# A change to a kernel

A Trainium2 kernel in raw Bass. Each change is traced through the code before it is run; then its result is given, and at the end why.

## The inputs

From the reference program:

~~~python
D_MODEL = 1024
BATCH = 1
SEQ = 512
DEPTH = 2
DEC_BATCH = 8
DEC_SEQ = 1
PAST_LEN = 2048
PAGE_SIZE = 128
N_MIXERS = 2
N_HEADS = 8
QK_NOPE_DIM = 128
QK_ROPE_DIM = 64
QK_HEAD_DIM = QK_NOPE_DIM + QK_ROPE_DIM
V_HEAD_DIM = 128
Q_LORA_RANK = D_MODEL // 2
KV_LORA_RANK = D_MODEL // 4
ROPE_THETA = 10000.0
CONV_WIDTH = 3
D_FF = 2816
EPS = 1e-6
Q_BLOCK = 128
ATTN_SCALE = QK_HEAD_DIM ** -0.5
kernel_name = "hybrid_mla_shortconv_macaron_step"
_drawn_inputs = setup_inputs
def setup_inputs(seed: int = 0) -> dict:
    key = jax.random.key(seed)
    ks = iter(jax.random.split(key, 40))
    f32 = jnp.float32
    def w(shape, fan_in):
        return jax.random.normal(next(ks), shape, f32) * (fan_in ** -0.5)
    def gain(shape):
        return 1.0 + 0.05 * jax.random.normal(next(ks), shape, f32)
    n_pages = PAST_LEN // PAGE_SIZE
    n_used = DEC_BATCH * n_pages
    n_pool = (n_used * 5) // 4
    x_prompt = jax.random.normal(next(ks), (BATCH, SEQ, D_MODEL), f32)
    x_sample = jax.random.normal(next(ks), (DEC_BATCH, DEC_SEQ, D_MODEL), f32)
    cache_latent = jax.random.normal(next(ks), (n_pool, PAGE_SIZE, KV_LORA_RANK), f32)
    cache_krope = jax.random.normal(next(ks), (n_pool, PAGE_SIZE, QK_ROPE_DIM), f32)
    state_conv = jax.random.normal(next(ks), (DEC_BATCH, CONV_WIDTH - 1, D_MODEL), f32)
    page_table = jax.random.permutation(next(ks), n_pool)[:n_used].reshape(DEC_BATCH, n_pages).astype(jnp.int32)
    return {
        "x_prompt": x_prompt, "x_sample": x_sample,
        "cache_latent": cache_latent, "cache_krope": cache_krope, "state_conv": state_conv,
        "page_table": page_table,
        "norm_ffn1": gain((DEPTH, D_MODEL)),
        "w_ffn1_gate": w((DEPTH, D_MODEL, D_FF), D_MODEL),
        "w_ffn1_up": w((DEPTH, D_MODEL, D_FF), D_MODEL),
        "w_ffn1_down": w((DEPTH, D_FF, D_MODEL), D_FF),
        "norm_mix": gain((DEPTH, D_MODEL)),
        "norm_ffn2": gain((DEPTH, D_MODEL)),
        "w_ffn2_gate": w((DEPTH, D_MODEL, D_FF), D_MODEL),
        "w_ffn2_up": w((DEPTH, D_MODEL, D_FF), D_MODEL),
        "w_ffn2_down": w((DEPTH, D_FF, D_MODEL), D_FF),
        "w_dq": w((D_MODEL, Q_LORA_RANK), D_MODEL),
        "q_a_norm": gain((Q_LORA_RANK,)),
        "w_uq": w((Q_LORA_RANK, N_HEADS, QK_HEAD_DIM), Q_LORA_RANK),
        "w_dkv": w((D_MODEL, KV_LORA_RANK + QK_ROPE_DIM), D_MODEL),
        "kv_a_norm": gain((KV_LORA_RANK,)),
        "q_norm": gain((QK_HEAD_DIM,)),
        "k_norm": gain((QK_HEAD_DIM,)),
        "w_uk": w((KV_LORA_RANK, N_HEADS, QK_NOPE_DIM), KV_LORA_RANK),
        "w_uv": w((KV_LORA_RANK, N_HEADS, V_HEAD_DIM), KV_LORA_RANK),
        "w_o_attn": w((N_HEADS, V_HEAD_DIM, D_MODEL), N_HEADS * V_HEAD_DIM),
        "w_conv_in": w((D_MODEL, 3 * D_MODEL), D_MODEL),
        "conv_w": w((CONV_WIDTH, D_MODEL), CONV_WIDTH),
        "w_conv_out": w((D_MODEL, D_MODEL), D_MODEL),
    }
def setup_inputs(seed=0):
    import zlib
    import numpy as np
    out = dict(_drawn_inputs(seed))
    spreads = {}
    factors = {'q_a_norm': 5.504, 'q_norm': 5.68, 'k_norm': 5.401}
    for name, (base, spread) in spreads.items():
        noise = np.random.default_rng([zlib.crc32(name.encode()), seed]).standard_normal(out[name].shape)
        drawn = base * np.exp(spread * noise) if base else spread * noise
        out[name] = __import__('jax').numpy.asarray(drawn.astype(out[name].dtype))
    for name, factor in factors.items():
        out[name] = (out[name] * factor).astype(out[name].dtype)
    return out
~~~

## The kernel

This version passes the check below. Parts that the changes do not touch are left out, as marked.

~~~python
from contextlib import ExitStack
import numpy as np
import concourse.bass as bass
from concourse import mybir
F32 = mybir.dt.float32
F32R = mybir.dt.float32r
I32 = mybir.dt.int32
ALU = mybir.AluOpType
ACT = mybir.ActivationFunctionType
AX = mybir.AxisListType
P = 128
D = 1024
KD = D // P
SEQ = 512
QT = SEQ // P
DEC = 8
T = SEQ + DEC
# ... lines 18 to 20 left out
H = 8
NOPE = 128
ROPE = 64
# ... lines 24 to 39 left out
RAW = 4
UC = 1024
DOWN = (8, 8, NF - 16)
# ... lines 43 to 54 left out
class Unit:
    in_parts = ()
    def __init__(self, base, it=0, step=0):
        assert step % RAW == 0
        self.slot, self.half = base % RAW, base % 2
        self.more = (KQ - 1) * sum(1 for q in Unit.in_parts if q % RAW == self.slot and q <= base)
        self.n = base + step * it
        self.turn = base // RAW + (step // RAW) * it
class Chain:
    def __init__(self, eng, sem):
        self.eng, self.sem, self.n = eng, sem, 0
    def link(self, ins):
        self.n += 1
        ins.then_inc(self.sem, 1)
        self.eng.wait_ge(self.sem, self.n)
def build(nc, a, out, stages=("ffn0", "mla", "ffn1", "ffn2", "conv", "ffn3")):
    ctx = ExitStack()
    with ctx:
        def sb(name, shape, dt=F32, scope=ctx):
            return scope.enter_context(nc.sbuf_tensor(name, shape, dt))
        def sem(name):
# ... lines 76 to 81 stand in the diff
        ident = sb("ident", [P, P])
        ones = sb("ones", [P, P])
        gain = sb("gain", [P, 72])
        acc = sb("acc", [P, T])
        sq = sb("sq", [P, T])
# ... lines 87 to 92 stand in the diff
        latnew = sb("latnew", [DEC, CL + 1])
        mla_rows = cosr[0:KQ + 4].rearrange("p t c -> p (t c)")[:, 0:P]
        st = sb("st", [P, 11, NT])
# ... lines 96 to 98 left out
        with ExitStack() as z:
            h_hi = sb("h_hi", [P, KD * T], F32R, z)
            h_lo = sb("h_lo", [P, KD * T], F32R, z)
        with ExitStack() as z:
            with ExitStack() as y:
                sqb = sb("sqb", [P, 8, T], F32, y)
            with ExitStack() as y:
# ... lines 106 to 109 left out
        with ExitStack() as m:
# ... lines 111 to 120 left out
        with ExitStack() as m:
# ... lines 122 to 134 left out
        with ExitStack() as m:
            wuk_hi = sb("wuk_hi", [P, KC, H * NOPE + 2 * H], F32R, m)
            wuk_lo = sb("wuk_lo", [P, KC, H * NOPE + H], F32R, m)
            with ExitStack() as r:
                q_n = sb("q_n", [P, H, T], F32, r)
                q_r = sb("q_r", [P, H // 2, T], F32, r)
# ... lines 141 to 143 left out
            with ExitStack() as r:
                k_n = sb("k_n", [P, H, SEQ], F32, r)
                k_r = sb("k_r", [P, H // 2, SEQ], F32, r)
# ... lines 147 to 219 left out
        weights_in = [sem(f"weights_in{i}") for i in range(RAW)]
        unit_hi_made, unit_lo_made, unit_used = sem("unit_hi_made"), sem("unit_lo_made"), sem("unit_used")
# ... lines 222 to 235 left out
        kr_made, job_read, turned, k_post_made = (
            sem("kr_made"), sem("job_read"), sem("turned"), sem("k_post_made"))
# ... lines 238 to 243 left out
        scores_made, neg_made, exp_made, pn_made, p_turned = (
            sem("scores_made"), sem("neg_made"), sem("exp_made"), sem("pn_made"), sem("p_turned"))
# ... lines 246 to 266 left out
        stats1_made, q_stats_made, stat_copied, stat_turned, diag_made = (
            sem("stats1_made"), sem("q_stats_made"), sem("stat_copied"), sem("stat_turned"), sem("diag_made"))
# ... lines 269 to 274 stand in the diff
        cache_ones = [sem("cache_ones0"), sem("cache_ones1")]
        state_in, state_T, state_copied = sem("state_in"), sem("state_T"), sem("state_copied")
# ... lines 277 to 287 left out
        CQ, KV, UQ, UK, UV, WO = 0, 4, 8, 14, 16, 18
# ... lines 289 to 301 left out
        def load_unit(sp, un, src, n, shape):
            if not (isinstance(un.n, int) and un.n < RAW):
                sp.wait_ge(unit_lo_made, un.n - RAW + 1)
            dst = raw[:, un.slot, 0:n].rearrange("p (k c) -> p k c", k=shape)
            sp.dma_start(dst, src).then_inc(weights_in[un.slot], 16)
        def split_hi(act, un, n=UC, dst=None):
            act.wait_ge(weights_in[un.slot], 16 * (un.turn + 1 + un.more))
            if not (isinstance(un.n, int) and un.n < 2):
                act.wait_ge(unit_used, un.n - 1)
# ... lines 311 to 313 left out
            nc.scalar.copy(w_hi[:, un.half, 0:n] if dst is None else dst, src).then_inc(unit_hi_made, 1)
        def split_lo(dve, un, n=UC, dst=None):
            dve.wait_ge(unit_hi_made, un.n + 1)
            src = raw[:, un.slot, 0:n]
            if dst is None:
                nc.vector.tensor_tensor(w_lo[:, un.half, 0:n], src, w_hi[:, un.half, 0:n],
                                        ALU.subtract).then_inc(unit_lo_made, 1)
            else:
                src = src.rearrange("p (k c) -> p k c", k=KC)
                nc.vector.tensor_tensor(dst[1], src, dst[0], ALU.subtract).then_inc(unit_lo_made, 1)
# ... lines 324 to 344 left out
        def publish_dve(dve, n, k):
            dve.wait_ge(hh_made, KD * n + k + 1)
            nc.vector.scalar_tensor_tensor(out=cols(h_lo, k * T, T), in0=cols(xT, k * T, T),
                                           scalar=cols(gain, KD * GAIN[n] + k, 1), in1=cols(h_hi, k * T, T),
                                           op0=ALU.mult, op1=ALU.subtract).then_inc(h_ready, 1)
# ... lines 350 to 353 left out
            nc.vector.tensor_tensor(acc[:], acc[:], sq[:], ALU.add).then_inc(acc_done, 1)
# ... lines 355 to 360 left out
        def norm_dve(dve, n):
# ... lines 362 to 366 left out
            nc.vector.tensor_scalar(two(inv[:]), slot(3), 1.0 / D, EPS, ALU.mult, ALU.add).then_inc(ms_made, 1)
# ... lines 368 to 373 left out
        def ffn_sp(sp, i, u0):
# ... lines 375 to 386 left out
            with sp.Fori(0, 2) as it:
                for j in range(12):
                    k0 = sum(DOWN[:j % 3])
                    nk = DOWN[j % 3]
                    load_unit(sp, Unit(u0 + 2 * NF + j, it, 12),
                              dw[:, k0:k0 + nk, bass.ds((4 * it + j // 3) * P, P)], nk * P, nk)
        def ffn_pe(pe, i, u0):
            n, f0 = FFN_NORM[i], NF * FFN_AT[i]
            def gate_up(it):
                first = isinstance(it, int)
                for j in range(4):
# ... lines 398 to 409 left out
                    mm.then_inc(unit_used, 1)
# ... lines 411 to 415 left out
            with pe.Fori(0, 2) as it:
                for j in range(12):
# ... lines 418 to 429 left out
                    mm.then_inc(unit_used, 1)
        def ffn_act(act, i, u0):
            n, f0 = FFN_NORM[i], NF * FFN_AT[i]
            def gate_up(it):
                for j in range(2):
# ... lines 435 to 442 left out
                    nc.scalar.copy(cols(g_hi, (2 * it + j) * T, T), hid_t[:]).then_inc(hid_hi_made, 1)
# ... lines 444 to 459 left out
        def ffn_dve(dve, i, u0):
            n, f0 = FFN_NORM[i], NF * FFN_AT[i]
            def gate_up(it):
                for j in range(2):
# ... lines 464 to 468 left out
                    dve.wait_ge(unit_used, Unit(u0 + 2 * j, it, 4).n + 1)
                    nc.vector.tensor_tensor(two(gate_t[:]), slot(2 * j), two(inv[:]), ALU.mult).then_inc(gate_scaled, 1)
                    split_lo(dve, Unit(u0 + 2 * j + 3, it, 4))
                    dve.wait_ge(unit_used, Unit(u0 + 2 * j + 1, it, 4).n + 1)
# ... lines 473 to 479 left out
                    nc.vector.tensor_tensor(cols(g_lo, (2 * it + j) * T, T), hid_t[:],
                                            cols(g_hi, (2 * it + j) * T, T), ALU.subtract).then_inc(hid_done, 1)
# ... lines 482 to 504 left out
        def add_sp(sp, u0, w, it):
            w = w.rearrange("(k p) d -> p k d", p=P)
            for j in range(4):
                load_unit(sp, Unit(u0 + j, it, 4), w[:, :, bass.ds((4 * it + j) * P, P)], UC, KD)
        def add_pe(pe, u0, n, mh, ml, operand=None):
            with pe.Fori(0, 2) as it:
                for j in range(4):
# ... lines 512 to 518 left out
                    mm.then_inc(unit_used, 1)
        def add_act(act, u0, n, publish=True):
# ... lines 521 to 528 left out
        def add_dve(dve, u0, n, publish=True):
            with dve.Fori(0, 2) as it:
                for j in range(4):
                    split_lo(dve, Unit(u0 + j + 2, it, 4))
                    dve.wait_ge(unit_used, Unit(u0 + j, it, 4).n + 1)
                    xk = two(cols(xT, (4 * it + j) * T, T))
                    nc.vector.tensor_tensor(xk, slot(j), xk, ALU.add).then_inc(x_ready, 1)
# ... lines 536 to 550 left out
        def conv_pe(pe, u0):
# ... lines 552 to 558 left out
            for j in range(3 * KD):
# ... lines 560 to 571 left out
                mm.then_inc(unit_used, 1)
# ... lines 573 to 583 left out
        def conv_act(act, u0):
            n = CONV_NORM
            def finish_tile(m):
                act.wait_ge(u_made, m + 1)
                nc.scalar.copy(tail[:, m, 0:2], ue[:, m % 2, DEC + SEQ:]).then_inc(tail_made, 1)
                nc.scalar.copy(tail[:, m, 2:], ue[:, m % 2, 0:DEC]).then_inc(tail_made, 1)
                act.wait_ge(z_made, m + 1)
                nc.scalar.copy(z_hi[:, m * T:(m + 1) * T], cz[:]).then_inc(zh_made, 1)
# ... lines 592 to 600 left out
            nc.scalar.copy(tail_nat[:, 0:512], ps[0:2 + DEC, 0, :]).then_inc(tails_copied[0], 1)
# ... lines 602 to 605 left out
        def conv_dve(dve, u0, step):
# ... lines 607 to 611 left out
            def finish_tile(m):
                dve.wait_ge(zh_made, m + 1)
                nc.vector.tensor_tensor(z_lo[:, m * T:(m + 1) * T], cz[:], z_hi[:, m * T:(m + 1) * T],
                                        ALU.subtract).then_inc(z_ready, 1)
                dve.wait_ge(z_ready, m + 1)
            for j in range(3 * KD):
# ... lines 618 to 629 left out
                dve.wait_ge(unit_used, u0 + j + 1)
# ... lines 631 to 659 left out
        J_KT = J_V + 2 * QT
        J_END = J_KT + 3 * QT
# ... lines 662 to 667 left out
        def q_wait(eng, u0, t):
            if t % 2 == 0:
                eng.wait_ge(q_even_made, t // 2 + 1)
            else:
                eng.wait_ge(unit_used, u0 + UQ + t // 2 + 1)
        def rows_wait(eng, u0, j):
            if j < J_V:
# ... lines 675 to 677 left out
                else:
                    eng.wait_ge(unit_used, u0 + UK + g + 1)
            else:
# ... lines 681 to 683 left out
                else:
                    eng.wait_ge(unit_used, u0 + UV + g + 1)
        def mla_sp(sp, u0):
# ... lines 687 to 707 left out
            for j in range(6):
                un = Unit(u0 + UQ + j)
                src = uq[:, :, 4 * j:4 * j + 4, NOPE:] if j < 2 else uq[:, :, 2 * j - 4:2 * j - 2, 0:NOPE]
                sp.wait_ge(unit_lo_made, un.n - RAW + 1)
# ... lines 712 to 714 left out
            for g in range(2):
                load_unit(sp, Unit(u0 + UK + g), wuk_src[:, :, g * 512:(g + 1) * 512], UC, KC)
            for g in range(2):
                load_unit(sp, Unit(u0 + UV + g), wuv_src[:, :, g * 512:(g + 1) * 512], UC, KC)
# ... lines 719 to 724 left out
            def sequence(b, s, used=None):
                cache = (cache0, cache1)[s]
                for p in range(PAGES):
# ... lines 728 to 732 left out
                    sp.dma_start(cache[:, p, 0:CL], a["cache_latent"][bass.ds(page, 1)].rearrange("o p c -> p (o c)")
                                 ).then_inc(cache_in[s][p // 4], 16)
# ... lines 735 to 744 stand in the diff
                for s in range(2):
                    sequence(2 * it + s, s, 2 * it + s - 1)
            add_sp(sp, u0 + WO, wo, 1)
        def rows_product(dst, hi, lo, wh, wl, start, stop):
            nc.tensor.matmul(dst, hi, wh, start=start, stop=False)
            nc.tensor.matmul(dst, hi, wl, start=False, stop=False)
            return nc.tensor.matmul(dst, lo, wh, start=False, stop=stop)
# ... lines 752 to 758 left out
        def mla_pe(pe, u0):
            n = MLA_NORM
            pe.wait_ge(x_ready, KD * n + 5)
            for m in range(KQ):
# ... lines 763 to 771 left out
                mm.then_inc(unit_used, 1)
# ... lines 773 to 780 left out
            for u in range(4):
                un = Unit(u0 + KV + u)
                pe.wait_ge(unit_lo_made, un.n + 1)
                for i in range(NT):
# ... lines 785 to 787 left out
                    for kk in range(2):
                        k = 2 * u + kk
                        c0 = k * T + col0(i)
# ... lines 791 to 793 left out
                mm.then_inc(unit_used, 1)
            def q_tile(t):
# ... lines 796 to 810 left out
                mm.then_inc(unit_used if t % 2 else q_even_made, 1)
# ... lines 812 to 855 left out
            def rows_bank(j):
# ... lines 857 to 859 left out
                else:
                    pe.wait_ge(job_read, j - 5)
# ... lines 862 to 864 left out
            for g in range(2):
                pe.wait_ge(unit_lo_made, u0 + UK + g + 1)
                for i in range(NT):
# ... lines 868 to 872 left out
                    mm.then_inc(rows_made if i < QT else unit_used, 1)
# ... lines 874 to 881 left out
            nc.tensor.transpose(ps[0:DEC, ZB, 0:P], accy[:, 0:DEC], ident[:]).then_inc(stat_turned, 1)
# ... lines 883 to 894 left out
            def v_tile(q):
# ... lines 896 to 904 left out
                mm.then_inc(rows_made if i < QT - 1 else unit_used, 1)
# ... lines 906 to 960 left out
        def absorb_dve(dve, step):
            dve.wait_ge(qa_hi_made, KC)
            for c in range(KC):
                o = Z_QA + c * H * DEC
                src = ps[:, ZB, o:o + H * DEC].rearrange("p (h b) -> p h b", h=H)
                ins = nc.vector.tensor_tensor(qa_lo[:, c].rearrange("p b h -> p h b"), src,
                                              qa_hi[:, c].rearrange("p b h -> p h b"), ALU.subtract)
            ins.then_inc(qa_made, 1)
# ... lines 969 to 972 left out
            step.link(nc.vector.tensor_tensor(qr2[0:ROPE, :, H:], qrT[:], qr2[0:ROPE, :, 0:H], ALU.subtract))
            step.link(nc.vector.memset(wuk_hi[:, :, H * NOPE + H:].bitcast(F32), 0.0))
            step.link(nc.vector.tensor_reduce(same_head[:], ident[:].rearrange("p (g r) -> p r g", g=GROUPS)[:, 0:H, :], AX.X,
                                              ALU.add))
        def prompt_pe(pe):
# ... lines 978 to 986 left out
            def turn(s):
# ... lines 988 to 992 left out
                    pe.wait_ge(pt_made, s - 1)
                for j in range(i + 1):
# ... lines 995 to 1016 stand in the diff
                    nk = (i + 1) * P
                    act.wait_ge(neg_made, s + 1)
                    if s >= 2:
# ... lines 1020 to 1025 stand in the diff
                    if e % QT == 0 and e:
                        act.wait_ge(o_made, e // QT)
                    i = e % QT
                    nc.scalar.copy(pt[:, 0:i + 1, i * P:(i + 1) * P],
                                   ps[:, 4 + e % 2, 0:(i + 1) * P].rearrange("p (j q) -> p j q", j=i + 1)).then_inc(pt_made, 1)
                if s >= 7 and (s - 7) % 4 == 0:
                    head_hi(act, (s - 7) // 4)
            head_hi(act, H - 1)
        def head_hi(act, h):
            act.wait_ge(o_made, h + 1)
            nc.scalar.copy(hv_hi[:, h, DEC:], ps[:, 6 + h % 2, :]).then_inc(o_hi_made, 1)
        def head_lo(dve, h):
# ... lines 1038 to 1049 stand in the diff
                if s >= 1:
                    e = s - 1
                    nk = (e % QT + 1) * P
                    dve.wait_ge(exp_made, e + 1)
# ... lines 1054 to 1059 stand in the diff
        SPAN = ((0, 384), (384, 384), (768, 264))
        def decode_pe(pe):
            def turn(s, t, g, it):
# ... lines 1063 to 1069 left out
                for c in range(KC):
                    nc.tensor.transpose(ps[:, o, c * P:(c + 1) * P], cache[:, t, c * P:(c + 1) * P], ident[:])
                if t % 4 == 0:
                    pe.wait_ge(kr_lo_made, 4 * (2 * it + s) + t // 4 + 1)
                nc.tensor.transpose(ps[:, o, CL:CL + P], kr_pair[:, t, :].bitcast(F32), ident[:]).then_inc(t_made, 1)
# ... lines 1075 to 1092 left out
            def pair(it, last):
                first = isinstance(it, int) and it == 0
# ... lines 1095 to 1117 left out
            def keys_at(s, t, g, w, b, prev):
                first = isinstance(g, int) and g < 2
# ... lines 1120 to 1129 left out
                for c in range(KC):
                    th, tl = latT_hi[:, t % 2, c * P:(c + 1) * P], latT_lo[:, t % 2, c * P:(c + 1) * P]
                    for q, (x, wd) in enumerate(((th, wuk_hi), (th, wuk_lo), (tl, wuk_hi))):
                        for e, (c0, nn) in enumerate(SPAN):
                            nn += H if c == 0 and q == 0 and e == 2 else 0
                            mm = nc.tensor.matmul(ps[:, o + e, 0:nn], x, wd[:, c, c0:c0 + nn],
# ... lines 1136 to 1151 left out
            for h in range(H):
                for c in range(KC):
# ... lines 1154 to 1160 stand in the diff
                    act.wait_ge(k_made, g - 1)
                o = 6 + t % 2
                nc.scalar.copy(krT[:, t % 2, :], ps[:, o, CL:CL + P]).then_inc(krt_made, 1)
                nc.scalar.copy(latT_hi[:, t % 2, :], ps[:, o, 0:CL]).then_inc(lath_made, 1)
            def squares(t, g, w):
# ... lines 1166 to 1169 left out
                for e, (c0, nn) in enumerate(SPAN):
                    nn = min(nn, H * NOPE - c0)
                    ins = nc.scalar.activation(ksq[:, t % 2, c0:c0 + nn], ps[:, o + e, 0:nn], ACT.Square)
                ins.then_inc(squares_made, 1)
# ... lines 1174 to 1185 left out
            def kr_hi(s, q, it):
                cache = (cache0, cache1)[s]
                act.wait_ge(cache_in[s][q], 128 * (it + 1))
                nc.scalar.copy(kr_pair[:, 4 * q:4 * q + 4, 0:ROPE], cache[:, 4 * q:4 * q + 4, KR:KR + ROPE]).then_inc(kr_hi_made, 1)
            def pair(it, last):
                first = isinstance(it, int) and it == 0
                for s in range(2):
                    for t in range(PAGES):
# ... lines 1194 to 1197 left out
                            kr_hi(s, t // 4 + 1, it)
                        if t == 14 and not (last and s == 1):
# ... lines 1200 to 1205 stand in the diff
            pair(0, False)
            with act.Fori(1, DEC // 2 - 1) as it:
# ... lines 1208 to 1212 left out
            nc.scalar.copy(hv_hi[:, :, 0:DEC], ps[:, 3, 0:H * DEC].rearrange("p (h b) -> p h b", h=H)).then_inc(os_hi_made, 1)
        def decode_pool(pool):
            pool.wait_ge(mx_made, 1)
            nc.gpsimd.partition_all_reduce(mxa[:], mx8[:], P, bass.bass_isa.ReduceOp.max).then_inc(mxa_made, 1)
            pool.wait_ge(s_new_read, 1)
            with pool.Fori(2, DEC + 1) as count:
# ... lines 1219 to 1225 stand in the diff
            def query(b):
                if not (isinstance(b, int) and b == 0):
# ... lines 1228 to 1234 left out
            def lo(t, g):
                dve.wait_ge(lath_made, g + 1)
                nc.vector.tensor_tensor(latT_lo[:, t % 2, :], ps[:, 6 + t % 2, 0:CL], latT_hi[:, t % 2, :],
                                        ALU.subtract).then_inc(latl_made, 1)
            def sums_of(s, t, g, w):
                o = 3 * (w % 2)
                dve.wait_ge(squares_made, g + 1)
                nc.vector.tensor_reduce(sc[:, s, t, :], ps[:, o + 2, 2 * P:2 * P + 2 * H].rearrange("p (a h) -> p h a", a=2), AX.X,
                                        ALU.add).then_inc(scores_copied, 1)
                nc.vector.tensor_reduce(kss[:, s, t, :], ksq[:, t % 2, :].rearrange("p (h d) -> p h d", h=H), AX.X,
                                        ALU.add).then_inc(kss_made, 1)
            def softmax_part(s, cnt, t, g, o=0):
                if t == 0:
                    dve.wait_ge(krq_made, cnt)
                    nc.vector.tensor_reduce(krs[:], krq[:], AX.X, ALU.add).then_inc(krs_made, 1)
                if t == 1:
                    dve.wait_ge(krs_made, cnt)
                    dve.wait_ge(kss_made, g)
                    nc.vector.tensor_tensor(kms[:], kss[:, s], krs[:].unsqueeze(2).to_broadcast([P, PAGES, H]),
                                            ALU.add).then_inc(kms_made, 1)
                    dve.wait_ge(kms_made, 2 * cnt - 1)
                    nc.vector.tensor_scalar(kms[:], kms[:], 1.0 / HD, EPS, ALU.mult, ALU.add).then_inc(kms_made, 1)
# ... lines 1257 to 1267 left out
                if t == 5:
                    dve.wait_ge(mxa_made, cnt)
                    nc.vector.tensor_tensor(sc[:, s], sc[:, s], mxa[:].unsqueeze(1).to_broadcast([P, PAGES + 1, H]),
                                            ALU.subtract).then_inc(sc_ready, 1)
# ... lines 1272 to 1284 left out
            def pair(it, last):
                first = isinstance(it, int) and it == 0
                for s in range(2):
                    b = 2 * it + s
                    for t in range(PAGES):
                        g = 2 * PAGES * it + PAGES * s + t
                        if not (last and s == 1 and t == PAGES - 1):
                            lo((t + 1) % PAGES, g + 1)
# ... lines 1293 to 1295 left out
                            kr_lo(1 - s, 0, 4 * (b + 1))
                        if not (first and s == 0):
# ... lines 1298 to 1303 stand in the diff
                dve.wait_ge(kr_hi_made, n + 1)
                nc.vector.tensor_tensor(kr_pair[:, 4 * q:4 * q + 4, ROPE:], cache[:, 4 * q:4 * q + 4, KR:KR + ROPE],
                                        kr_pair[:, 4 * q:4 * q + 4, 0:ROPE], ALU.subtract).then_inc(kr_lo_made, 1)
            kr_lo(0, 0, 0)
            lo(0, 0)
# ... lines 1309 to 1316 left out
            nc.vector.tensor_tensor(hv_lo[:, :, 0:DEC], ps[:, 3, 0:H * DEC].rearrange("p (h b) -> p h b", h=H),
                                    hv_hi[:, :, 0:DEC], ALU.subtract).then_inc(os_lo_made, 1)
        def mla_act(act, u0):
            n = MLA_NORM
            hi = lambda u, m_=UC, dst=None: split_hi(act, Unit(u0 + u), m_, dst)
# ... lines 1322 to 1325 left out
            for m in range(KQ):
                hi(m + 2, UC if m < 2 else nkv)
                if m == 0:
                    act.wait_ge(gainq_made, 1)
                act.wait_ge(unit_used, u0 + CQ + m + 1)
# ... lines 1331 to 1345 left out
            act.wait_ge(unit_used, u0 + KV + 4)
# ... lines 1347 to 1352 left out
            for t in range(12):
# ... lines 1354 to 1359 left out
                if t < 4:
                    if t >= 2:
                        act.wait_ge(swapped, t - 1)
                    nc.scalar.copy(two(qrw[:, t % 2, :]), src).then_inc(raw_copied, 1)
# ... lines 1364 to 1368 left out
                if t == 6:
                    act.wait_ge(tv_made, 2)
                    nc.scalar.copy(lt_hi[:, :, 0:DEC], ps[:, XB, 0:KC * DEC].rearrange("p (c q) -> p c q", c=KC)).then_inc(tv_hi_made, 1)
# ... lines 1372 to 1374 left out
            def keys(g, i):
# ... lines 1376 to 1386 left out
                nc.scalar.copy(sq[:, NOPE:NOPE + 1], ps[:, KB[j % 6], 0:1]).then_inc(job_read, 1)
            for i in range(NT):
                keys(0, i)
            hi(16)
            act.wait_ge(q_stats_made, 1)
            nc.scalar.copy(two(accy[:]), ps[:, XB:XB + 2, 0:HALF]).then_inc(stat_copied, 1)
# ... lines 1393 to 1395 left out
            hi(17)
            root(3, rk[:], stat8[:])
            def value(q):
                g, i = q // QT, q % QT
                rows_wait(act, u0, J_V + q)
                nc.scalar.copy(v[:, i, g * 512:(g + 1) * 512], ps[:, KB[(J_V + q) % 6], :]).then_inc(job_read, 1)
            def wuk_rows(r):
                act.wait_ge(wuk_turned, r + 1)
                nc.scalar.copy(wukT[:, 2 * r:2 * r + 2, :].rearrange("p h c -> p (h c)"), ps[:, XB, :]).then_inc(wukT_made, 1)
            act.wait_ge(row_root, 3)
            value(0)
            value(1)
# ... lines 1408 to 1414 stand in the diff
            folded = ps[:, ZB, Z_FOLD:Z_FOLD + H * DEC].rearrange("p (h b) -> p h b", h=H)
            nc.scalar.copy(qr2[:, :, 0:H].rearrange("p b h -> p h b"), folded).then_inc(qr2_hi_made, 1)
            nc.scalar.copy(qrT[:].rearrange("p b h -> p h b"), folded[0:ROPE]).then_inc(qrT_made, 1)
            value(5)
# ... lines 1419 to 1425 stand in the diff
            for c in range(KC):
                o = Z_QA + c * H * DEC
                src = ps[:, ZB, o:o + H * DEC].rearrange("p (h b) -> p h b", h=H)
                nc.scalar.copy(qa_hi[:, c].rearrange("p b h -> p h b"), src).then_inc(qa_hi_made, 1)
            act.wait_ge(rows_out, 16 * 4)
            for i in range(QT):
                for part in range(3):
                    act.wait_ge(turned, 3 * i + part + 1)
# ... lines 1434 to 1441 stand in the diff
        def mla_dve(dve, u0, step):
            n = MLA_NORM
            link = step.link
            def lo(u, m_=UC, dst=None):
                split_lo(dve, Unit(u0 + u), m_, dst)
            nkv = 2 * (CL + ROPE)
            def rec(index, dst, tmp, src, scale):
                link(nc.vector.tensor_scalar(tmp, src, scale, EPS, ALU.mult, ALU.add))
# ... lines 1450 to 1456 left out
            link(nc.vector.tensor_copy(halves(swap)[:, :, 0, :], halves(ident)[:, :, 1, :]))
            link(nc.vector.tensor_copy(halves(swap)[:, :, 1, :], halves(ident)[:, :, 0, :]))
            link(nc.vector.tensor_tensor(fold[:].rearrange("p (a c) -> p a c", a=2),
                                         ident[:, 0:ROPE].unsqueeze(1).to_broadcast([P, 2, ROPE]),
                                         ident[:, ROPE:].unsqueeze(1).to_broadcast([P, 2, ROPE]), ALU.add))
            link(nc.vector.memset(qrp[:], 0.0))
            nc.vector.memset(mq[:], 1.0).then_inc(mla_consts, 1)
            for m in range(KQ):
# ... lines 1465 to 1468 left out
                lo(m + 2, UC if m < 2 else nkv)
# ... lines 1470 to 1472 left out
                nc.vector.scalar_tensor_tensor(out=two(cq_lo[:, c]), in0=slot(m), scalar=gainq[:, m:m + 1], in1=two(cq_hi[:, c]),
                                               op0=ALU.mult, op1=ALU.subtract).then_inc(cq_made, 1)
                if m >= 1:
                    if m >= 2:
                        dve.wait_ge(accy_made, m - 1)
                    nc.vector.tensor_tensor(accy[:], accy[:], sq[:], ALU.add).then_inc(accy_made, 1)
            dve.wait_ge(accy_made, KQ - 1)
            link(nc.vector.tensor_scalar(accy[:], accy[:], HD * EPS / QR, None, ALU.mult))
            nc.vector.scalar_tensor_tensor(out=accy[:], in0=acc[:], scalar=HD * EPS * EPS / D, in1=accy[:],
                                           op0=ALU.mult, op1=ALU.add).then_inc(ext_made, 1)
# ... lines 1483 to 1493 left out
            def q_leave(e):
                dve.wait_ge(sqq_made, e + 1)
                src = slot(QSLOT[e % 3])
                if e < 4:
                    nc.vector.tensor_tensor(two(q_r[:, e, :]), src, two(cosT[:]), ALU.mult).then_inc(q_left, 1)
                else:
                    nc.vector.tensor_scalar(two(q_n[:, e - 4, :]), src, gqc[:, 0:1], None, ALU.mult).then_inc(q_left, 1)
            def q_turn(p):
# ... lines 1502 to 1507 left out
                nc.vector.tensor_tensor(q_r[:, p, :], q_r[:, p, :], rope_t[:], ALU.add).then_inc(qr_made, 1)
# ... lines 1509 to 1537 left out
            nc.vector.tensor_tensor(lt_lo[:, :, DEC:].rearrange("p c (i q) -> p i c q", i=QT),
                                    ps[:, XB:XB + 2, :].rearrange("p b (e c q) -> p (b e) c q", e=2, c=KC),
                                    lt_hi[:, :, DEC:].rearrange("p c (i q) -> p i c q", i=QT), ALU.subtract).then_inc(tv_lo_made, 1)
            q_leave(6)
            dve.wait_ge(tv_hi_made, 2)
            nc.vector.tensor_tensor(lt_lo[:, :, 0:DEC], ps[:, XB, 0:KC * DEC].rearrange("p (c q) -> p c q", c=KC),
                                    lt_hi[:, :, 0:DEC], ALU.subtract).then_inc(tv_lo_made, 1)
# ... lines 1545 to 1558 left out
            def k_keep(g, i):
                j = NT * g + i
                dve.wait_ge(job_read, j + 1)
# ... lines 1562 to 1573 left out
            link(nc.vector.tensor_scalar(order(mq[0:DEC, QT, :]), group(ps[0:DEC, ZB, 0:P]), 1.0 / HD, EPS ** 3,
                                         ALU.mult, ALU.add))
            nc.vector.reciprocal(mqi[:], mq[:]).then_inc(row_rec, 1)
            dve.wait_ge(ksum_made, 8 * NT)
            link(nc.vector.tensor_tensor(stat8[:], rk[:], st[:, krss, :].unsqueeze(2).to_broadcast([P, NT, H]), ALU.add))
            rec(3, stat8[:], stat8[:], stat8[:], 1.0 / HD)
            dve.wait_ge(row_root, 3)
            nc.vector.tensor_tensor(diag[:], qs[0:DEC, QT, :].unsqueeze(2).to_broadcast([DEC, H, DEC]),
                                    ident[0:DEC, 0:DEC].unsqueeze(1).to_broadcast([DEC, H, DEC]), ALU.mult).then_inc(diag_made, 1)
            lo(17)
# ... lines 1584 to 1596 left out
            nc.vector.tensor_tensor(qsT[:], q_n[:, :, 0:DEC], qsb, ALU.mult).then_inc(qsT_made, 1)
            for e in range(2):
                r = slice(e * ROPE, (e + 1) * ROPE)
                pick = lambda w: w.rearrange("p (a e) b -> p a e b", e=2)[:, :, e, :]
                ins = nc.vector.tensor_tensor(pick(qrp[r]), q_r[r, :, 0:DEC], pick(qsb[r]), ALU.mult)
# ... lines 1602 to 1610 stand in the diff
            nc.vector.tensor_tensor(s_new[:], s_new[:], own[:], ALU.add).then_inc(s_new_read, 1)
            nc.vector.memset(cache0[:, :, ONE:ONE + 2], 1.0).then_inc(cache_ones[0], 1)
            prompt_dve(dve, step)
# ... lines 1614 to 1620 stand in the diff
                    a["norm_ffn1"][1], a["norm_mix"][1], a["norm_ffn2"][1]] + [a["conv_w"][j] for j in range(CONV)]
            for t in range(QT):
                sp.dma_start(x_nat[:, t, :], a["x_prompt"][0, t * P:(t + 1) * P, :]).then_inc(x_in, 16)
# ... lines 1624 to 1626 left out
        def start_pool(pool):
            step = Chain(pool, pool_step)
            step.link(nc.gpsimd.memset(ident[:], 0.0))
            nc.gpsimd.affine_select(out=ident[:], in_=ident[:], compare_op=ALU.not_equal, fill=1.0, base=0,
                                    pattern=[[-1, P]], channel_multiplier=1).then_inc(ident_made, 1)
            step.link(nc.gpsimd.memset(ones[:], 1.0))
            step.link(nc.gpsimd.memset(causal[:], 0.0))
            step.link(nc.gpsimd.affine_select(out=causal[:], in_=causal[:], compare_op=ALU.is_ge, fill=NEG, base=0,
# ... lines 1635 to 1639 left out
        def start_pe(pe):
# ... lines 1641 to 1643 left out
            nc.tensor.transpose(ps[:, 7, 0:72], gain_rows[:], ident[0:72, 0:72]).then_inc(gains_T, 1)
            for k in range(KD):
# ... lines 1646 to 1652 left out
                nc.tensor.transpose(ps[:, 2 * s + 1, 0:DEC], xs_nat[:, k * P:(k + 1) * P],
                                    ident[0:DEC, 0:DEC]).then_inc(xt_made, 1)
# ... lines 1655 to 1676 left out
        def end_pe(pe):
            pe.wait_ge(x_ready, final_x())
            for t in range(NT):
                c0, w = col0(t), width(t)
# ... lines 1681 to 1688 left out
        def end_copy(eng, copy, half):
            for t in range(NT):
# ... lines 1691 to 1694 left out
                copy(y_nat[0:w, t % 2, half * 512:(half + 1) * 512], ps[0:w, 2 * (t % 4) + half, :]).then_inc(y_copied[half], 1)
# ... lines 1696 to 1709 left out
        def _(sp):
# ... lines 1711 to 1720 left out
        def _(pool):
# ... lines 1722 to 1725 left out
        def _(pe):
# ... lines 1727 to 1736 left out
        def _(act):
# ... lines 1738 to 1747 left out
        def _(dve):
# ... lines 1749 to 1795 left out
~~~

## The check

Each version is built for the chip and then run in the instruction-level simulator with its race detector on. The run must end, and the outputs must be finite and agree with the reference within bounds. A version can fail by a data race, a semaphore race, a deadlock, NaN or inf, wrong values, a read of memory that it has not written, or a refusal by the build. The simulator fills memory that was never written with NaN and refuses most reads of bytes that still belong to an earlier tile. The race detector takes semaphore waits and drains, with what follows from them, as order. Queue order serves between TensorE's matmuls and transposes, except in the row-tile case below; on another engine it does not order a compute instruction's write after an earlier compute instruction's read, whatever the distance. It also counts as data races, when nothing orders them, two engines on one PSUM bank and 32-partition quadrant, reads included; two matmuls from different row tiles of one tiling mode into one bank and quadrant; and two Pool instructions in which different Q7 cores both read or both write the same 16 partitions, the cores being counted from each operand's start partition. A wait on an engine's compute instruction covers its earlier compute instructions. Most reads of SBUF or PSUM bytes last written under another tensor's name are refused, padding included.

## Change 1, to the kernel above

~~~diff
--- before.py
+++ after.py
@@ -76,6 +76,8 @@
             return ctx.enter_context(nc.semaphore(name))
         ps = ctx.enter_context(nc.psum_tensor("ps", [P, 8, 512], F32))
         xT = sb("xT", [P, KD * T])
+        with ExitStack() as z:
+            rope_hl = sb("rope_hl", [P, RAW, UC], F32R, z)
         raw = sb("raw", [P, RAW, UC])
         w_hi = sb("w_hi", [P, 2, UC], F32R)
         w_lo = sb("w_lo", [P, 2, UC], F32R)
@@ -87,6 +89,9 @@
         inv = sb("inv", [P, T])
         causal = sb("causal", [P, P])
         own = sb("own", [DEC, DEC, H])
+        with ExitStack() as z:
+            ident_r = sb("ident_r", [P, P], F32R, z)
+            causal_r = sb("causal_r", [P, P], F32R, z)
         cosr = sb("cosr", [P, NT, RH])
         sinr = sb("sinr", [P, NT, RH])
         kr = inv[:, HD:HD + NT * ROPE].rearrange("p (t c) -> p t c", t=NT)
@@ -269,6 +274,7 @@
         qsb_made, qsT_made, qrp_made, qr_folded, qrT_made = (
             sem("qsb_made"), sem("qsT_made"), sem("qrp_made"), sem("qr_folded"), sem("qrT_made"))
         rows_made, k_copied = sem("rows_made"), sem("k_copied")
+        split_hi_made, split_done, masks_made = sem("split_hi_made"), sem("split_done"), sem("masks_made")
         os_hi_made, os_lo_made = (
             sem("os_hi_made"), sem("os_lo_made"))
         cache_in = [[sem(f"cache{i}_in{g}") for g in range(PAGES // 4)] for i in range(2)]
@@ -735,10 +741,10 @@
                     sp.dma_start(cache[:, p, KR:], a["cache_krope"][bass.ds(page, 1)].rearrange("o p c -> p (o c)")
                                  ).then_inc(cache_in[s][p // 4], 16)
             wo = a["w_o_attn"].rearrange("h v d -> (h v) d")
-            add_sp(sp, u0 + WO, wo, 0)
             sp.wait_ge(s_new_read, 1)
             sequence(0, 0)
             sp.wait_ge(attn_left, 1)
+            add_sp(sp, u0 + WO, wo, 0)
             sequence(1, 1)
             sp.dma_start(wuv_raw[:], wuv_src).then_inc(wuv_in, 16)
             with sp.Fori(1, DEC // 2) as it:
@@ -995,22 +1001,64 @@
                     mm = nc.tensor.transpose(ps[:, 4 + s % 2, j * P:(j + 1) * P], pn[:, s % 2, j * P:(j + 1) * P], ident[:])
                 mm.then_inc(p_turned, 1)
             pe.wait_ge(job_read, J_END)
+            pe.wait_ge(masks_made, 2)
             for s in range(QT * H + 3):
                 if s < QT * H:
                     h, i = s // QT, s % QT
-                    c0 = DEC + i * P
-                    r = ROPE * (h % 2)
+                    qh, ql, kh, kl = head_parts(h)
+                    qrh, qrl, krh, krl = rope_parts(h)
+                    c = slice(i * P, (i + 1) * P)
                     nk = (i + 1) * P
+                    if i == 0:
+                        pe.wait_ge(split_done, h + 1)
                     if s >= 4:
                         pe.wait_ge(exp_made, s - 3)
-                    nc.tensor.matmul(ps[:, i, 0:nk], q_n[:, h, c0:c0 + P], k_n[:, h, 0:nk], start=True, stop=False)
-                    nc.tensor.matmul(ps[:, i, 0:nk], q_r[r:r + ROPE, h // 2, c0:c0 + P], k_r[r:r + ROPE, h // 2, 0:nk],
-                                     start=False, stop=True).then_inc(scores_made, 1)
+                    o = ps[:, i, 0:nk]
+                    nc.tensor.matmul(o, qh[:, c], kh[:, 0:nk], start=True, stop=False)
+                    nc.tensor.matmul(o, qh[:, c], kl[:, 0:nk], start=False, stop=False)
+                    nc.tensor.matmul(o, ql[:, c], kh[:, 0:nk], start=False, stop=False)
+                    nc.tensor.matmul(ps[:, i, i * P:nk], ident_r[:], causal_r[:], start=False, stop=False)
+                    nc.tensor.matmul(o, qrh[:, c], krh[:, 0:nk], start=False, stop=False)
+                    nc.tensor.matmul(o, qrh[:, c], krl[:, 0:nk], start=False, stop=False)
+                    nc.tensor.matmul(o, qrl[:, c], krh[:, 0:nk], start=False, stop=True).then_inc(scores_made, 1)
                 if s >= 6 and (s - 6) % 4 == 0:
                     values((s - 6) // 4)
                 if 2 <= s < QT * H + 2:
                     turn(s - 2)
-        def prompt_act(act):
+        def head_parts(h):
+            return (w_hi[:, h % 2, 0:SEQ], w_lo[:, h % 2, 0:SEQ], w_hi[:, h % 2, SEQ:], w_lo[:, h % 2, SEQ:])
+        def pair_parts(p):
+            q, k = rope_hl[:, p % 2, :], rope_hl[:, 2 + p % 2, :]
+            return q[:, 0:SEQ], q[:, SEQ:], k[:, 0:SEQ], k[:, SEQ:]
+        def rope_parts(h):
+            r = ROPE * (h % 2)
+            return [w[r:r + ROPE] for w in pair_parts(h // 2)]
+        def head_split_act(act, h):
+            qh, _, kh, _ = head_parts(h)
+            if h >= 2:
+                act.wait_ge(scores_made, QT * (h - 1))
+            nc.scalar.copy(qh, q_n[:, h, DEC:]).then_inc(split_hi_made, 1)
+            nc.scalar.copy(kh, k_n[:, h, :]).then_inc(split_hi_made, 1)
+            if h % 2 == 0:
+                qrh, _, krh, _ = pair_parts(h // 2)
+                nc.scalar.copy(qrh, q_r[:, h // 2, DEC:]).then_inc(split_hi_made, 1)
+                nc.scalar.copy(krh, k_r[:, h // 2, :]).then_inc(split_hi_made, 1)
+        def head_split_dve(dve, h):
+            qh, ql, kh, kl = head_parts(h)
+            dve.wait_ge(split_hi_made, 6 * (h // 2) + (4 if h % 2 == 0 else 6))
+            nc.vector.tensor_tensor(ql, q_n[:, h, DEC:], qh, ALU.subtract)
+            ins = nc.vector.tensor_tensor(kl, k_n[:, h, :], kh, ALU.subtract)
+            if h % 2 == 0:
+                qrh, qrl, krh, krl = pair_parts(h // 2)
+                nc.vector.tensor_tensor(qrl, q_r[:, h // 2, DEC:], qrh, ALU.subtract)
+                ins = nc.vector.tensor_tensor(krl, k_r[:, h // 2, :], krh, ALU.subtract)
+            ins.then_inc(split_done, 1)
+        def prompt_act(act, u0):
+            nc.scalar.copy(ident_r[:], ident[:]).then_inc(masks_made, 1)
+            nc.scalar.copy(causal_r[:], causal[:]).then_inc(masks_made, 1)
+            act.wait_ge(unit_used, u0 + WO)
+            act.wait_ge(job_read, J_END)
+            head_split_act(act, 0)
             for s in range(QT * H + 3):
                 if s < QT * H:
                     h, i = s // QT, s % QT
@@ -1020,6 +1068,8 @@
                         act.wait_ge(p_turned, s - 1)
                     nc.scalar.activation(pn[:, s % 2, 0:nk], ps[:, i, 0:nk], ACT.Exp, bias=nb[:, s:s + 1],
                                          scale=qs[:, i, h:h + 1], accum_out=sums[:, s:s + 1]).then_inc(exp_made, 1)
+                    if i == 0 and h + 1 < H:
+                        head_split_act(act, h + 1)
                 if 2 <= s < QT * H + 2:
                     e = s - 2
                     act.wait_ge(p_turned, e + 1)
@@ -1038,12 +1088,12 @@
             dve.wait_ge(o_hi_made, h + 1)
             nc.vector.tensor_tensor(hv_lo[:, h, DEC:], ps[:, 6 + h % 2, :], hv_hi[:, h, DEC:], ALU.subtract).then_inc(o_lo_made, 1)
         def prompt_dve(dve, step):
+            head_split_dve(dve, 0)
             for s in range(QT * H + 1):
                 if s < QT * H:
                     h, i = s // QT, s % QT
                     nk = (i + 1) * P
                     dve.wait_ge(scores_made, s + 1)
-                    step.link(nc.vector.tensor_tensor(ps[:, i, i * P:nk], ps[:, i, i * P:nk], causal[:], ALU.add))
                     step.link(nc.vector.tensor_reduce(mxp[:, s:s + 1], ps[:, i, 0:nk], AX.X, ALU.max))
                     nc.vector.scalar_tensor_tensor(out=nb[:, s:s + 1], in0=mxp[:, s:s + 1], scalar=-1.0,
                                                    in1=qs[:, i, h:h + 1], op0=ALU.mult, op1=ALU.mult).then_inc(neg_made, 1)
@@ -1054,6 +1104,8 @@
                     step.link(nc.vector.reciprocal(rs[:, e:e + 1], sums[:, e:e + 1]))
                     nc.vector.tensor_scalar(pn[:, e % 2, 0:nk], pn[:, e % 2, 0:nk], rs[:, e:e + 1], None,
                                             ALU.mult).then_inc(pn_made, 1)
+                if s % QT == 1 and s // QT + 1 < H:
+                    head_split_dve(dve, s // QT + 1)
                 if s >= 8 and s % 4 == 0:
                     head_lo(dve, s // 4 - 2)
             head_lo(dve, H - 1)
@@ -1154,7 +1206,7 @@
                     mm = nc.tensor.matmul(ps[:, 3, h * DEC:(h + 1) * DEC], wuv_raw[:, c, h * VD:(h + 1) * VD], oT[:, c, h, :],
                                           start=(c == 0), stop=(c == KC - 1))
             mm.then_inc(os_made, 1)
-        def decode_act(act):
+        def decode_act(act, hi):
             def latT(t, g):
                 act.wait_ge(t_made, g + 1)
                 if not (isinstance(g, int) and g < 2):
@@ -1200,6 +1252,8 @@
                             kr_hi(1 - s, 0, it + s)
                         if not (first and s == 0):
                             softmax_part(1 - s, 2 * it + s, t)
+                        if first and s == 1 and t in (4, 9):
+                            hi(t // 5)
                         squares(t, g, (PAGES + 1) * s + t + (t >= PAGES // 2))
             kr_hi(0, 0, 0)
             latT(0, 0)
@@ -1219,7 +1273,7 @@
                 pool.wait_ge(s_new_read, 1)
                 pool.wait_ge(mx_made, count)
                 nc.gpsimd.partition_all_reduce(mxa[:], mx8[:], P, bass.bass_isa.ReduceOp.max).then_inc(mxa_made, 1)
-        def decode_dve(dve, step):
+        def decode_dve(dve, step, unit_lo):
             step.link(nc.vector.memset(sc[:, :, PAGES, :], NEG))
             step.link(nc.vector.memset(pr[:], 0.0))
             nc.vector.memset(cache1[:, :, ONE:ONE + 2], 1.0).then_inc(cache_ones[1], 1)
@@ -1298,6 +1352,8 @@
                             softmax_part(1 - s, b, t, g, 3 * (((PAGES + 1) * s + PAGES // 2) % 2))
                         if t == PAGES - 1 and not (last and s == 1):
                             query(b + 1)
+                        if first and s == 1 and t in (4, 9):
+                            unit_lo(t // 5)
                         sums_of(s, t, g, (PAGES + 1) * s + t + (t >= PAGES // 2))
             def kr_lo(s, q, n):
                 cache = (cache0, cache1)[s]
@@ -1408,7 +1464,6 @@
             wuk_rows(0)
             value(2)
             value(3)
-            hi(18)
             wuk_rows(1)
             value(4)
             act.wait_ge(qr_folded, 1)
@@ -1419,7 +1474,6 @@
             wuk_rows(2)
             value(6)
             value(7)
-            hi(19)
             wuk_rows(3)
             act.wait_ge(qa_heads, 1)
             nc.scalar.copy(kr_newT[:], ps[0:ROPE, ZB, Z_KR:Z_KR + DEC]).then_inc(kr_newT_made, 1)
@@ -1434,8 +1488,8 @@
                     dst = k_n[:, 4 * part:4 * part + 4, i * P:(i + 1) * P] if part < 2 else k_r[:, :, i * P:(i + 1) * P]
                     nc.scalar.copy(dst, ps[:, KB[(J_KT + 3 * i + part) % 6], :].rearrange("p (e q) -> p e q", e=4)
                                    ).then_inc(job_read, 1)
-            prompt_act(act)
-            decode_act(act)
+            prompt_act(act, u0)
+            decode_act(act, lambda u: hi(WO + u))
             add_act(act, u0 + WO, n + 1, publish=False)
         def wuk_part(w, g):
             return w[:, :, g * 512:(g + 1) * 512]
@@ -1602,9 +1656,7 @@
             ins.then_inc(qrp_made, 1)
             for i in range(1, QT):
                 k_scale(i)
-            lo(18)
             absorb_dve(dve, step)
-            lo(19)
             dve.wait_ge(s_new_raw, 1)
             step.link(nc.vector.tensor_tensor(s_new[:], ps[0:DEC, ZB, Z_NEW:Z_NEW + H * DEC].rearrange("p (b h) -> p b h", b=DEC),
                                               rk[0:DEC, QT, :].unsqueeze(1).to_broadcast([DEC, DEC, H]), ALU.mult))
@@ -1614,7 +1666,7 @@
             dve.wait_ge(o_lo_made, H)
             nc.vector.memset(rden[:], 0.0).then_inc(attn_left, 1)
             dve.wait_ge(attn_left, 1)
-            decode_dve(dve, step)
+            decode_dve(dve, step, lambda u: lo(WO + u))
             add_dve(dve, u0 + WO, n + 1, publish=False)
         def start_sp(sp):
             rows = [a["norm_ffn1"][0], a["norm_mix"][0], a["norm_ffn2"][0],
~~~

### Trace

**Step 1. Hunks in order.**
- `rope_hl` [P, 4, 1024] F32R is opened and closed just before `raw`.
- `ident_r` and `causal_r` [P, P] F32R are opened and closed just before `cosr` and `sinr`.
- Semaphores `split_hi_made`, `split_done`, `masks_made` are added.
- SP: `add_sp(sp, u0 + WO, wo, 0)` moves behind `sp.wait_ge(attn_left, 1)`.
- `prompt_pe`: two fp32 score matmuls become seven F32R ones in bank i, with the mask added by PE; it waits on `masks_made` and `split_done`.
- New helpers place head parts in `w_hi`/`w_lo` and rope parts in `rope_hl`.
- `prompt_act` writes the masks, waits, and splits heads. `prompt_dve` splits the low parts and loses the mask add.
- `hi(18)`, `hi(19)`, `lo(18)`, `lo(19)` move into the first decode pair, s=1, t=4 and t=9.

**Step 2. What do the short-lived tensors overlie?** The scope of `rope_hl` closes before `raw` is allocated. Both take 4·1024·4 = 16384 bytes per partition, so slot k of `rope_hl` is slot k of `raw`. `ident_r` and `causal_r` take 512 bytes each over the start of `cosr` and what follows. With rope 64 and RH = 32 (RH's line is left out), `cosr` and `sinr` would take 5·32·4 = 640 bytes each, 1280 together, which contain the 1024. Permanent space does not grow.

**Step 3. Is anything still using `raw`, `w_hi` or `w_lo` when head 0 is split?** The last units loaded before the move are UV+0 and UV+1, units u0+16 and u0+17. ACT runs `act.wait_ge(unit_used, u0 + WO)`, a value of u0+18, which unit 17's last matmul supplies; `rows_wait` uses the same number as `u0 + UV + g + 1`. That matmul follows `unit_lo_made`, which follows DVE's read of `raw`, which waited `unit_hi_made` after ACT's read. All three kinds of reader are therefore finished, both halves of the weight buffers included. DVE's first `ql` write waits `split_hi_made` ≥ 4, behind the same ACT wait. The moved `add_sp` leaves no DMA in flight into `raw`.

**Step 4. Are the sources of the split ready?** `k_n` and `k_r` are written by ACT's own copies carrying `job_read`, and ACT adds `act.wait_ge(job_read, J_END)`, so its read-back is semaphore-ordered. `q_n` and `q_r` come from DVE. ACT waited `qr_folded`, a PE product of `qrp`, whose DVE increment `qrp_made` comes after the queries' writes. DVE's reads of all four follow `split_hi_made`, which carries those orders on.

**Step 5. The mask copies.** ACT writes over `cosr` and `sinr` after its waits on `turned` and `qa_heads`, which come behind the transposes of roped key rows and the new rope key. The printed code shows no later use of the tables, though the rope lines themselves are left out. `causal` is built by Pool. Where other engines first wait for it is left out; ACT's long chain of DVE and PE waits plausibly covers it, but no printed line proves it. PE's `pe.wait_ge(masks_made, 2)` covers both writes.

**Step 6. Counts of `split_hi_made`.** Head 0 adds 4, head 1 adds 2 (6), head 2 adds 4 (10), head 3 adds 2 (12), head 7 ends at 24. DVE waits 6·0+4=4, 6, 6+4=10, 12, and for head 7 18+6=24. They match. `split_done` rises by one per head, and PE waits h+1.

**Step 7. Can a later split overwrite parts being read?** For head 2, ACT waits `scores_made` ≥ 4, meaning head 0's four blocks are done; half 0 held head 0. For head 7 the wait is 24, heads 0 to 5, and half 1 held head 5. Pair 2 (head 4) reuses slots 0 and 2 of pair 0, heads 0 and 1; the wait is 12, heads 0 to 2. DVE's earlier reads of the high parts precede `split_done` and so precede those scores. DVE's own low writes come behind `split_hi_made`, after the same ACT wait. No reader is exposed.

**Step 8. Can the loop lock?** At s=0 PE needs `split_done` 1; ACT and DVE supply it before their loops. DVE s=0 sends `neg_made` 1, ACT does exp 0, then splits head 1 with no scores wait. DVE at s=1 waits `exp_made` 1 and then `split_hi_made` 6, giving `split_done` 2. PE issues scores 1 to 3 without it and needs it at s=4. Before s=4, PE's turn(1) at s=3 needs DVE's s=2 work, which comes after that split and needs only score 2.
Middle: at s=16 ACT splits head 5, needing `scores_made` 16, already implied by `neg_made` 17. Last: s=24 splits head 7 with a wait of 24; PE wants it at s=28, and DVE makes it at s=25. No cycle.

**Step 9. PSUM and arithmetic.** Block s uses bank s%4, and PE waits `exp_made` ≥ s−3, so block s−4 has been read by DVE (through `neg_made`) and ACT. The first matmul starts over columns 0:nk, so the mask's columns i·128:nk already have bits set and accumulate. `ident_r` transposed times `causal_r` gives `causal`, the same block DVE used to add. Three products hi·hi, hi·lo, lo·hi serve both nope and rope. Do the 64-row rope matmuls clash between row tiles? All three in a block use one tile; odd and even heads meet in a bank only four blocks apart, separated by `exp_made`. Each DVE subtract has both inputs at partition 0, so the Trainium skill's warning on inputs in different quadrants does not apply.

**Step 10. The removed mask add.** It was linked on `step` before the reduce. The reduce now directly follows `dve.wait_ge(scores_made, s + 1)`, and `Chain` counts its own links, so no constant goes stale.

**Step 11. SP and the moved units.** `load_unit` for units 18 to 21 waits `unit_lo_made` ≥ u0+15 to u0+18. Unit 17's low split brings u0+18, so no moved split is required. `attn_left` is raised after `o_lo_made` H, behind every score and value product, so the DMA write over `rope_hl` is ordered. `raw` is then fully rewritten under its own name before it is read.

**Step 12. Splits in decode.** `first and s == 1 and t in (4, 9)` calls hi(18) and hi(19) once, only in pair(0). Weight DMAs are issued before `sequence(1, 1)`, on which s=1 itself depends, so they need nothing from decode. `split_hi` waits `unit_used` ≥ u0+17 and u0+18, both met. That alone would not protect `w_hi` from score matmuls, but ACT has waited `neg_made` 32, behind `scores_made` 32. DVE's `unit_lo` stands at the same trips, waits `unit_hi_made`, and reaches u0+20. `add_dve` begins with `Unit(u0 + j + 2)`, as before. The second `add_sp` waits from u0+19 up, which these splits and the add loop deliver.

**Step 13. Weighing.** No fault was found. The riskiest new access is the rope split into the bytes of `raw`, closed by `act.wait_ge(unit_used, u0 + WO)` going in and by `sp.wait_ge(attn_left, 1)` before `add_sp` coming out. What remains open is the order of Pool's `causal` before ACT's new read, and the last reads of the rope tables, both in left-out lines. The forecast is that the version passes.

Verdict before the run: it passes the check (chance of passing: 85 in 100).

### Result

The version passed the check. It also gave the right result on a Trainium2 chip.

## Why change 1 passed

A near version failed with a data race:

~~~text
RaceCondition: Single-core race (core 0)
READ(k_n) without proper synchronization with prior op WRITE(k_n) which is Activation instruction #278, but this READ is only synchronized with Activation instructions through #277.
Prior Instruction I-13646 : ACT TensorCopy wait:S[turned]>=7 out=[dt.float32@k_n_set+256:[[4096, 128], [512, 4], [1, 128]]] in=[dt.float32@ps_set+3072:[[4096, 128], [1, 512]]]  update:S[job_read]++1
Current Instruction I-13661 : ACT TensorCopy out=[dt.float32r@w_hi_set+512:[[2048, 128], [1, 512]]] in=[dt.float32@k_n_set:[[4096, 128], [1, 512]]]  update:S[split_hi_made]++1
  Fil
~~~

From that version to this one:

~~~diff
--- before.py
+++ after.py
@@ -1058,4 +1058,5 @@
             nc.scalar.copy(causal_r[:], causal[:]).then_inc(masks_made, 1)
             act.wait_ge(unit_used, u0 + WO)
+            act.wait_ge(job_read, J_END)
             head_split_act(act, 0)
             for s in range(QT * H + 3):
~~~

The easiest break is `head_split_act(act, 0)`: ACT itself copies `k_n[:, h, :]`, which ACT wrote a few instructions earlier with `job_read` increments. The line `act.wait_ge(job_read, J_END)` keeps it right.

The near version differs only by lacking that wait. Its message names a write into `k_n` that waits `turned` ≥ 7, so 3·2+0+1: i = 2, part 0, at element 256. The read is the key copy of the first head split: elements 0 to 511 of `k_n`, copied into `w_hi` from element 512. The copy is Activation #278, and the read is ordered only through #277.

Likely that partial order comes through PE. `rows_bank` makes PE wait `job_read` ≥ j − 5 before reusing a bank, and ACT then waits on `turned`. With j = J_END − 1 this covers J_END − 6 copies. The last six, i = 2 and i = 3 with three parts each, stay uncovered, and the named copy is the first of them.

The deciding rule is the check's and the message's: ACT's queue order does not make its own write visible to its later read. In the kernel before the change, PE read `k_n` behind `pe.wait_ge(job_read, J_END)`.

The trace in hindsight. The forecast was right. Step 4 decided it: it names ACT's read-back of `k_n` and `k_r` and closes it with the `J_END` wait, exactly what the near version lacks. The counts in steps 3, 6, 7, 8, 11 and 12 recount correctly, for example 4, 6, 10, 12 and 24 for `split_hi_made`, and u0+15 to u0+18 for the moved loads.

Steps 2 and 5 rested on left-out lines for RH, the rope tables' last reads and Pool's `causal`, and step 4 partly did for the order behind `qr_folded`. The pass settles these doubts for the simulator, and the chip gave the right result.

To carry over. When a change makes ScalarE read a buffer that ScalarE itself wrote earlier, look for a wait on the full count of those writes' semaphore before the first read; bank-reuse waits through another engine can leave the last few copies uncovered.
